# A change to a kernel

A Trainium2 kernel in raw Bass. Each change is traced through the code before it is run; then its result is given, and at the end why.

## The inputs

From the reference program:

~~~python
D_MODEL = 1024
BATCH = 1
SEQ = 256
DEPTH = 2
HEAD_DIM = 64
ROT_DIM = HEAD_DIM // 4
ROPE_THETA = 500000.0
Q_BLOCK = 128
NEG = -1e30
EPS = 1e-6
NSA_HEADS = 8
NSA_GROUPS = 2
NSA_REP = NSA_HEADS // NSA_GROUPS
CMP_LEN = 32
CMP_STRIDE = 16
CMP_HIDDEN = 256
SEL_LEN = 64
SEL_BLOCKS = 16
WINDOW = 512
DSA_HEADS = 8
IDX_HEADS = 8
IDX_DIM = 64
DSA_TOPK = 256
PEER_HEADS = 8
PEER_QDIM = 256
N_KEYS = 128
N_EXPERTS = N_KEYS * N_KEYS
PEER_HALF_TOPK = 16
PEER_TOPK = 16
PEER_TOKEN_BLOCK = 128
PLE_DIM = 256
MIX_A = NSA_HEADS * HEAD_DIM
MIX_B = DSA_HEADS * HEAD_DIM
IN_SIZES = (
    MIX_A,
    6 * NSA_GROUPS * HEAD_DIM,
    3 * NSA_HEADS,
    MIX_B,
    2 * HEAD_DIM,
    IDX_HEADS * IDX_DIM,
    IDX_DIM,
    IDX_HEADS,
    2 * D_MODEL,
)
IN_COLS = sum(IN_SIZES)
kernel_name = 'hybrid_nsa_dsa_peer_ple'
_drawn_inputs = setup_inputs
def setup_inputs(seed: int = 0) -> dict:
    key = jax.random.key(seed)
    ks = jax.random.split(key, 24)
    f32 = jnp.float32
    L = DEPTH
    def nrm(k, shape, scale):
        return jax.random.normal(k, shape, f32) * scale
    def gain(k, shape):
        return 1.0 + 0.05 * jax.random.normal(k, shape, f32)
    offset = jax.random.randint(ks[2], (BATCH, 1), 0, 1024, dtype=jnp.int32)
    positions = offset + jnp.arange(SEQ, dtype=jnp.int32)[None, :]
    return {
        'x': nrm(ks[0], (BATCH, SEQ, D_MODEL), 1.0),
        'p': nrm(ks[1], (DEPTH, BATCH, SEQ, PLE_DIM), 1.0),
        'positions': positions,
        'attn_norm': gain(ks[3], (L, D_MODEL)),
        'w_in': nrm(ks[4], (L, D_MODEL, IN_COLS), D_MODEL ** -0.5),
        'nsa_qk_gain': gain(ks[5], (L, 4, HEAD_DIM)),
        'cmp_pos': nrm(ks[6], (L, 2, CMP_LEN, HEAD_DIM), 0.1),
        'cmp_w1': nrm(ks[7], (L, 2, CMP_LEN * HEAD_DIM, CMP_HIDDEN), (CMP_LEN * HEAD_DIM) ** -0.5),
        'cmp_w2': nrm(ks[8], (L, 2, CMP_HIDDEN, HEAD_DIM), CMP_HIDDEN ** -0.5),
        'dsa_qk_gain': gain(ks[9], (L, 2, HEAD_DIM)),
        'w_branch_a': nrm(ks[10], (L, MIX_A, D_MODEL), MIX_A ** -0.5),
        'w_branch_b': nrm(ks[11], (L, MIX_B, D_MODEL), MIX_B ** -0.5),
        'w_out': nrm(ks[12], (L, D_MODEL, D_MODEL), 0.5 * D_MODEL ** -0.5),
        'ffn_norm': gain(ks[13], (L, D_MODEL)),
        'peer_wq': nrm(ks[14], (L, D_MODEL, PEER_HEADS * PEER_QDIM), D_MODEL ** -0.5),
        'peer_sub_keys': nrm(ks[15], (L, 2, N_KEYS, PEER_QDIM // 2), (PEER_QDIM // 2) ** -0.5),
        'peer_u': nrm(ks[16], (L, N_EXPERTS, D_MODEL), D_MODEL ** -0.5),
        'peer_v': nrm(ks[17], (L, N_EXPERTS, D_MODEL), PEER_HEADS ** -0.5),
        'ple_w': nrm(ks[18], (L, PLE_DIM, D_MODEL), PLE_DIM ** -0.5),
        'ple_gate_w': nrm(ks[19], (L, D_MODEL, D_MODEL), D_MODEL ** -0.5),
        'ple_norm': gain(ks[20], (L, D_MODEL)),
    }
def setup_inputs(seed=0):
    import zlib
    import numpy as np
    out = dict(_drawn_inputs(seed))
    spreads = {}
    factors = {'nsa_qk_gain': 3.166, 'dsa_qk_gain': 2.887}
    for name, (base, spread) in spreads.items():
        noise = np.random.default_rng([zlib.crc32(name.encode()), seed]).standard_normal(out[name].shape)
        drawn = base * np.exp(spread * noise) if base else spread * noise
        out[name] = jnp.asarray(drawn.astype(out[name].dtype))
    for name, factor in factors.items():
        out[name] = (out[name] * factor).astype(out[name].dtype)
    return out
~~~

## The kernel

This version passes the check below. Parts that the changes do not touch are left out, as marked.

~~~python
from contextlib import ExitStack
import concourse.bass as bass
from concourse import mybir
F32 = mybir.dt.float32
F32R = mybir.dt.float32r
BF16 = mybir.dt.bfloat16
I32 = mybir.dt.int32
U32 = mybir.dt.uint32
ALU = mybir.AluOpType
ACT = mybir.ActivationFunctionType
AX = mybir.AxisListType
P = 128
DEPTH, SEQ, D = 2, 256, 1024
NT = SEQ // P
NK = D // P
HD = 64
HEADS = 8
ROT2 = HD // 8
EPS = 1e-6
NEG = -1e30
GONE = -3e38
SCALE = HD ** -0.5
CMP_STRIDE, CMP_LEN, NCMP = 16, 32, 15
CP = 16
TOPK_ROUNDS = 64 // 8
PICKS = 16
NKEYS = 128
PLE = 256
C_NQ, C_KS, C_KW, C_DQ, C_KB, C_IQ, C_IK = 0, 512, 640, 768, 1280, 1344, 1856
C_VS, C_VW, C_CK, C_CV, C_VB, C_NG, C_IW = 1920, 2048, 2176, 2304, 2432, 2496, 2520
ROW = 2528
ROPE_SLOTS, NORM_SLOTS = 30, 21
ROW_BLOCKS = [(b * 512, min(512, ROW - b * 512)) for b in range((ROW + 511) // 512)]
BLK = 1024
B_ROW = 0
B_GATE = B_ROW + 4 * len(ROW_BLOCKS)
B_W1 = B_GATE + 16
B_BR = B_W1 + 8
B_OUT = B_BR + 8
B_WQ = B_OUT + 8
B_EXP = B_WQ + 16
NCHUNK = 128
B_PLEW = B_EXP + 2 * NCHUNK
B_PLEG = B_PLEW + 2
RING = 2
PAIRS = -(-(B_PLEG + 8) // 2)
PAIRS += -PAIRS % RING
ACT_HOTS = (1, 1)
BODY = 2
Q_GA, Q_GF, Q_GAIN, Q_CGAIN = 0, 8, 16, 16 + NORM_SLOTS * HD
Q_POS = Q_CGAIN + HD
Q_W2 = Q_POS + 32
Q_SUB = Q_W2 + 4 * HD
Q_END = Q_SUB + 2 * NKEYS
Q_PT = Q_END
Q_PLEN = Q_PT + 2 * SEQ
NPARAM = Q_PLEN + D
T_NQ, T_DQ, T_IQ, T_KS, T_KW, T_KB, T_IK = 0, 4, 8, 12, 14, 16, 17
T_SRC = [c + 128 * j for c in (C_NQ, C_DQ, C_IQ) for j in range(4)]
ITEMS = [(b, t, hf) for b in range(3) for t in range(NT) for hf in range(2)]
def build(nc, x_in, stream, params, positions, inv_freq, out):
    ctx = ExitStack()
    with ctx:
        def sb(name, shape, dt=F32):
            return ctx.enter_context(nc.sbuf_tensor(name, shape, dt))
        layer_sems = []
        def sem(name, cleared=True):
            s = ctx.enter_context(nc.semaphore(name))
            if cleared:
                layer_sems.append(s)
            return s
        ps = ctx.enter_context(nc.psum_tensor("ps", [P, 8, 512], F32))
        x = sb("x", [P, NT, D])
        hT = sb("hT", [P, NK, SEQ])
        hs = sb("hs", [P, 2, NK * SEQ], F32R)
        split = sb("split", [P, 2, 2, 2, BLK], F32R)
# ... lines 77 to 92 left out
        rest = hT[:, :, :].rearrange("p k t -> p (k t)")
# ... lines 94 to 97 left out
        G = big[:, :].rearrange("p (t i) -> p t i", t=SEQ)
        used = [0]
        def carve(n, *dims, **kw):
            a = big[:, used[0]:used[0] + n]
            used[0] += n
            assert used[0] <= SEQ * NKEYS
            return a.rearrange(*dims, **kw) if dims else a
# ... lines 105 to 110 left out
        Z = carve(2 * 16 * 2 * CP, "p (v j g n) -> p v j g n", v=2, j=16, g=2)
# ... lines 112 to 132 left out
        yT = carve(2 * 4 * SEQ, "p (m k t) -> p m k t", m=2, k=4)
# ... lines 134 to 146 left out
        which = carve(2 * NT * 128, "p (v t h k) -> p v t h k", v=2, t=NT, h=HEADS)
# ... lines 148 to 179 left out
        def bank(b, lo=0, hi=512):
            return ps[:, b, lo:hi]
# ... lines 182 to 187 left out
        pair_free = sem("pair_free", False)
# ... lines 189 to 231 left out
        yT_ready = sem("yT_ready")
# ... lines 233 to 248 left out
        hs_hi = sem("hs_hi")
        hs_lo = sem("hs_lo")
        w_hi = sem("w_hi")
        w_used = sem("w_used")
# ... lines 253 to 262 left out
        pg_ps = sem("pg_ps")
        pg_ready = sem("pg_ready")
        ENGINES = 4
        block = ctx.enter_context(nc.Block())
        @block.sync
        def _(sp):
# ... lines 269 to 273 left out
            with sp.Fori(1, DEPTH * PAIRS // RING) as turn:
                for s in range(RING):
                    need = sp.snap(turn * RING + (s + 1 - RING))
                    src = sp.snap(turn * RING + s)
                    sp.wait_ge(pair_free, need)
                    sp.dma_start(ring[:, s, :, :],
                                 stream[bass.ds(src, 1)].rearrange("o p b c -> p (o b) c")).then_inc(pair_full[s], 16)
            sp.wait_ge(layer_go, DEPTH)
            sp.dma_start(out.rearrange("o (t p) d -> p (o t) d", p=P), x[:, :, :]).then_inc(out_dma, 16)
            sp.wait_ge(out_dma, 16)
        @block.gpsimd
        def _(g):
# ... lines 286 to 307 left out
            with g.Fori(0, DEPTH) as layer:
# ... lines 309 to 323 left out
                g.drain().then_inc(layer_done, 1)
                g.wait_ge(layer_done, layer * ENGINES + ENGINES)
                g.sem_inc(layer_over, 1)
                for s in layer_sems:
# ... lines 328 to 330 left out
        def _(a):
# ... lines 332 to 336 left out
            def norm_squares():
                for t in range(NT):
                    a.activation(junk, x[:, t, :], ACT.Square, accum_out=ss[:, t:t + 1])
                    a.drain()
                a.drain().then_inc(squares, 1)
            def norm_hT(m, b0, gain):
                for j in range(4):
                    a.wait_ge(xT_ps, 4 * m + j + 1)
                    for k in (2 * j, 2 * j + 1):
                        src = bank(b0 + j, (k % 2) * SEQ, (k % 2 + 1) * SEQ)
                        ins = a.activation(hT[:, k, :], src, ACT.Copy,
                                           scale=1.0 if gain is None else par[:, gain + k:gain + k + 1])
                    ins.then_inc(hT_ready, 1)
                    if gain is not None:
                        a.drain()
                        a.activation(hs[:, 0, 2 * j * SEQ:(2 * j + 2) * SEQ], rest[:, 2 * j * SEQ:(2 * j + 2) * SEQ],
                                     ACT.Copy).then_inc(hs_hi, 1)
            with a.Fori(0, DEPTH) as layer:
                mine = params[bass.ds(layer, 1)].rearrange("o p c -> p (o c)")
                a.dma_start(par, mine[:, 0:Q_END]).then_inc(params_in, 16)
                a.dma_start(pT[:, :], mine[:, Q_PT:Q_PLEN]).then_inc(params_in, 16)
                norm_squares()
                turns = PAIRS // RING * 16
                def round_pair(p):
                    a.wait_ge(pair_full[p % RING], layer * turns + 16 * (p // RING + 1))
                    if p >= 2:
                        a.wait_ge(w_used, p - 1)
                    for blk in range(2):
                        a.activation(split[:, p % 2, blk, 0, :], ring[:, p % RING, blk, :], ACT.Copy).then_inc(w_hi, 1)
                round_pair(0)
                round_pair(1)
                a.wait_ge(params_in, 32)
                norm_hT(0, 4, Q_GA)
                for cb, (c0, w) in enumerate(ROW_BLOCKS):
                    round_pair(2 * cb + 2)
                    for t in range(NT):
                        n = cb * NT + t
                        a.wait_ge(row_ps, n + 1)
                        a.activation(rows[:, t, c0:c0 + w], bank(n % 4, 0, w), ACT.Copy).then_inc(row_ready, 1)
                    round_pair(2 * cb + 3)
                a.drain()
# ... lines 378 to 391 left out
                for n in range(9):
                    if n == 4:
                        a.wait_ge(cmp_ps, 3)
                        a.activation(hidT[:, :, :], bank(0, 256, 320).rearrange("p (f c) -> p f c", f=2),
                                     ACT.Copy).then_inc(hid_ready, 1)
                    a.wait_ge(qk_ps, n + 1)
                    a.activation(qkT[:, 2 * n:2 * n + 2, :], bank(4 + n % 4).rearrange("p (s t) -> p s t", s=2),
                                 ACT.Copy).then_inc(qk_ready, 1)
                for t in range(NT):
                    keys = (t + 1) * P
# ... lines 402 to 420 left out
                def exps(i):
                    _, t, _ = ITEMS[i]
                    a.wait_ge(sm_ready, i + 1)
                    if i >= 2:
                        a.wait_ge(pT_ps, i - 1)
                    for h in range(4):
                        ins = a.activation(prob[:, i % 2, h, 0:(t + 1) * P], sm[:, i % 2, h, 0:(t + 1) * P], ACT.Exp,
                                           scale=SCALE, bias=nmax[:, i, h:h + 1], accum_out=sums[:, i, h:h + 1])
                    a.drain().then_inc(prob_ready, 1)
                def copies(i):
                    _, t, _ = ITEMS[i]
                    a.wait_ge(pT_ps, i + 1)
                    if i >= 2:
                        a.wait_ge(o_ps, i - 1)
                    for b in range(t + 1):
                        ins = a.activation(probT[:, i % 2, b, :], bank(4 + b), ACT.Copy)
                    ins.then_inc(pT_ready, 1)
                for i in range(len(ITEMS)):
                    exps(i)
                    if i == 0:
                        a.wait_ge(pcT_ps, 1)
                        a.activation(relu[:, 0:1, :], bank(6, 0, 256).rearrange("p (h s) -> p h s", h=1),
                                     ACT.Copy).then_inc(pcT_ready, 1)
                    if i:
                        copies(i - 1)
                copies(len(ITEMS) - 1)
                for n in range(4):
                    a.wait_ge(yT_ps, n + 1)
                    a.activation(yT[:, n // 2, 2 * (n % 2):2 * (n % 2) + 2, :],
                                 bank(n).rearrange("p (k t) -> p k t", k=2), ACT.Copy).then_inc(yT_ready, 1)
                a.wait_ge(xn_ready, 2)
                norm_squares()
                norm_hT(1, 4, Q_GF)
                def key_copies(h):
                    for t in range(NT):
                        a.wait_ge(ks_ps, h * NT + t + 1)
                        a.activation(keyscore[:, t, 2 * h:2 * h + 2, :],
                                     bank(2 + t, 0, 2 * P).rearrange("p (c n) -> p c n", c=2), ACT.Copy).then_inc(ks_ready, 1)
                for n in range(HEADS):
                    a.wait_ge(q_ps, n + 1)
                    a.activation(qPT[:, 2 * n:2 * n + 2, :], bank(n % 2).rearrange("p (c t) -> p c t", c=2),
                                 ACT.Copy).then_inc(q_ready, 1)
                    if n:
                        key_copies(n - 1)
                key_copies(HEADS - 1)
                first_pair = B_EXP // 2
                def round_block(slot, blk):
                    a.activation(split[:, slot, blk, 0, :], ring[:, slot, blk, :], ACT.Copy).then_inc(hi_ready, 1)
                def gelu(j, acts, weights):
                    a.wait_ge(act_ps, acts)
                    a.wait_ge(wgt_ready, weights)
                    a.activation(act[:, j % 2, :], bank(4 + j % 2, 0, SEQ), ACT.Gelu_apprx_tanh).then_inc(act_ready, 1)
                for p, blks in ((first_pair, (0, 1)), (first_pair + 1, (0,))):
                    a.wait_ge(pair_full[p % RING], layer * turns + 16 * (p // RING + 1))
                    for blk in blks:
                        round_block(p % RING, blk)
                a.wait_ge(gexp_in, 1)
                a.activation(expo[:, :, :, :], expo[:, :, :, :], ACT.Exp).then_inc(gexp_out, 1)
                a.wait_ge(pickT_ps, 1)
                a.activation(pickT[:, 0:2, :], bank(6).rearrange("p (v t) -> p v t", v=2), ACT.Copy).then_inc(pickT_ready, 1)
                a.activation(neg2[:, :], bank(6, SEQ, 2 * SEQ), ACT.Copy, scale=-1.0)
                a.activation(pickT[:, 2, :], bank(7, 0, SEQ), ACT.Copy).then_inc(pickT_ready, 1)
                a.drain()
                a.sem_inc(g_ready, 2)
                def hots(b, step, token):
                    a.wait_ge(g_ps, step + 1)
                    for j in range(4 - ACT_HOTS[b], 4):
                        a.activation(onehot2[:, b, j, :], iota[:, :], ACT.Abs, bias=neg2[:, token(j)])
                    a.drain()
                    for j in range(4 - ACT_HOTS[b], 4):
                        ins = a.activation(onehot2[:, b, j, :], onehot2[:, b, j, :], ACT.Relu, scale=-2.0,
                                           bias=pickT[:, 2, token(j)])
                    ins.then_inc(act_hot_ready, 1)
                def table(b, step, at):
                    a.wait_ge(g_ps, step + 3)
                    a.activation(big[:, at], bank(6 + b), ACT.Copy).then_inc(g_ready, 1)
                hots(0, 0, lambda j: slice(j, j + 1))
                with a.Fori(0, SEQ // 8 - 1) as i:
# ... lines 499 to 507 left out
                with a.Fori(0, NCHUNK // BODY - 1) as i:
                    for j in range(BODY):
                        gelu(j, i * BODY + (j + 1), i * BODY + (j + 1))
                        round_block((first_pair + 1 + j) % RING, 1)
                        slot, step = (first_pair + 2 + j) % RING, (first_pair + 2 + j) // RING
                        a.wait_ge(pair_full[slot], layer * turns + (i * 16 + 16 * (step + 1)))
                        a.wait_ge(wgt_used, i * BODY + (j + 3))
                        round_block(slot, 0)
# ... lines 516 to 520 left out
                for n in range(4):
                    a.activation(pw[:, n // 2, (n % 2) * 512:(n % 2) * 512 + 512], bank(4 + n), ACT.Copy)
                a.drain()
                for t in range(NT):
                    a.activation(junk, pw[:, t, :], ACT.Square, accum_out=psq[:, t:t + 1])
                    a.drain()
                a.drain().then_inc(pw_ready, 1)
                a.wait_ge(xn_ready, 4)
                norm_squares()
                norm_hT(2, 0, None)
                a.wait_ge(pg_ps, 1)
                for n in range(4):
                    a.activation(gate[:, n // 2, (n % 2) * 512:(n % 2) * 512 + 512], bank(4 + n),
                                 ACT.Sigmoid).then_inc(pg_ready, 1)
                a.drain().then_inc(layer_done, 1)
                a.wait_ge(layer_go, layer + 1)
        @block.vector
        def _(v):
# ... lines 539 to 567 left out
            v.wait_ge(consts_pool, 1)
            def rsqrt_mean(step, src, n, meanwhile=()):
                v.tensor_scalar(rms_steps[step], src, 1.0 / n, EPS, ALU.mult, ALU.add).then_inc(rms_in, 1)
                for p in meanwhile:
                    rest_of_pair(p)
                v.wait_ge(rms_out, step + 1)
            def norm_x(m):
                v.wait_ge(squares, m + 1)
                rsqrt_mean((0, 3, 5)[m], ss[:, :], D)
                for t in range(NT):
                    ins = v.tensor_scalar(xn[:, t, :], x[:, t, :], rstd[:, t:t + 1], None, ALU.mult)
                ins.then_inc(xn_ready, 1)
            def rope(lo, hi, c, s, shape):
# ... lines 581 to 591 left out
                v.tensor_tensor(parts[1], hi, s, ALU.mult)
                v.tensor_tensor(parts[2], hi, c, ALU.mult)
                v.tensor_tensor(parts[3], lo, s, ALU.mult)
                v.drain()
                v.tensor_tensor(lo, parts[0], parts[1], ALU.subtract)
                return v.tensor_tensor(hi, parts[2], parts[3], ALU.add)
            def rest_of_hT(m):
                for j in range(4):
                    part = slice(2 * j * SEQ, (2 * j + 2) * SEQ)
                    v.wait_ge(hs_hi, 4 * m + j + 1)
                    v.tensor_tensor(hs[:, 1, part], rest[:, part], hs[:, 0, part].bitcast(F32),
                                    ALU.subtract).then_inc(hs_lo, 1)
            def rest_of(slot, block):
                return v.tensor_tensor(split[:, slot, block, 1, :], ring[:, slot, block, :],
                                       split[:, slot, block, 0, :].bitcast(F32), ALU.subtract)
            def rest_of_pair(p):
                for blk in range(2):
                    v.wait_ge(w_hi, 2 * p + blk + 1)
                    ins = rest_of(p % RING, blk)
                ins.then_inc(pair_free, 1)
            with v.Fori(0, DEPTH) as layer:
                norm_x(0)
                rest_of_pair(0)
                rest_of_hT(0)
                for p in range(1, B_GATE // 2 + 2):
                    rest_of_pair(p)
                v.wait_ge(row_ready, 2 * len(ROW_BLOCKS))
                v.wait_ge(params_in, 32)
# ... lines 620 to 705 left out
                def topk_round():
                    for t in range(NT):
                        v.max(top8[:, t, :], score[:, t, 0:(t + 1) * P])
                    v.drain()
                    for t in range(NT):
                        v.match_replace(score[:, t, 0:(t + 1) * P], top8[:, t, :], score[:, t, 0:(t + 1) * P], GONE)
                    v.drain()
                def dsa_mask():
                    for t in range(NT):
                        keys = (t + 1) * P
                        v.tensor_scalar(dmask[:, t, 0:keys], score[:, t, 0:keys], 0.5 * GONE, NEG, ALU.is_gt, ALU.mult)
                    v.drain()
                    for t in range(NT):
                        keys = (t + 1) * P
                        v.tensor_tensor(dmask[:, t, 0:keys], dmask[:, t, 0:keys], causal[:, SEQ - keys:SEQ], ALU.add)
                    v.drain()
# ... lines 722 to 745 left out
                def weighted(i):
                    b, t, hf = ITEMS[i]
                    v.wait_ge(prob_ready, i + 1)
                    v.reciprocal(coef[:, i, :], sums[:, i, :])
                    v.drain()
                    if b < 2:
                        v.tensor_tensor(coef[:, i, :], coef[:, i, :],
                                        sg[:, t, 8 * (b + 1) + 4 * hf:8 * (b + 1) + 4 * hf + 4], ALU.mult)
                        v.drain()
                    v.wait_ge(o_ps, i + 1)
                    cf = coef[:, i, :].unsqueeze(2).broadcast_to([P, 4, HD])
                    src = bank(6 + i % 2, 0, 256).rearrange("p (h d) -> p h d", h=4)
                    if b == 2:
                        v.tensor_tensor(y[:, 1, t, 256 * hf:256 * hf + 256].rearrange("p (h d) -> p h d", h=4),
                                        src, cf, ALU.mult)
                    else:
                        v.tensor_tensor(o_tmp[:, 0:256].rearrange("p (h d) -> p h d", h=4), src, cf, ALU.mult)
                        v.drain()
                        v.tensor_tensor(y[:, 0, t, 256 * hf:256 * hf + 256], y[:, 0, t, 256 * hf:256 * hf + 256],
                                        o_tmp[:, 0:256], ALU.add)
                    v.drain().then_inc(y_added, 1)
# ... lines 767 to 781 left out
                def compressed_out():
                    for t in range(NT):
                        v.wait_ge(oc_ps, t + 1)
                        v.tensor_tensor(y[:, 0, t, :].rearrange("p (h d) -> p h d", h=HEADS),
                                        bank(4 + t).rearrange("p (h d) -> p h d", h=HEADS),
                                        ccoef[:, t, :].unsqueeze(2).broadcast_to([P, HEADS, HD]), ALU.mult)
                    v.drain().then_inc(y_added, 1)
# ... lines 789 to 794 left out
                    if i == 1:
                        compressed_out()
                    if i >= 2:
                        weighted(i - 2)
                    if i < TOPK_ROUNDS:
                        topk_round()
                weighted(len(ITEMS) - 2)
                weighted(len(ITEMS) - 1)
                v.wait_ge(mg_ready, 8)
                for m in range(NK):
                    v.wait_ge(br_ps, m + 1)
                    v.tensor_tensor(gate_prod[:, 0:SEQ], bank(4 + m % 4, 0, SEQ), gateT[:, m, :], ALU.mult)
                    v.tensor_tensor(gate_prod[:, SEQ:2 * SEQ], bank(4 + m % 4, SEQ, 2 * SEQ), gateT[:, NK + m, :], ALU.mult)
                    v.drain()
                    v.tensor_tensor(mergedT[:, m, :], gate_prod[:, 0:SEQ], gate_prod[:, SEQ:2 * SEQ],
                                    ALU.add)
                    v.drain().then_inc(br_ready, 1)
                v.wait_ge(wo_ps, 1)
                for n in range(4):
                    xs = x[:, n // 2, (n % 2) * 512:(n % 2) * 512 + 512]
                    v.tensor_tensor(xs, bank(n), xs, ALU.add)
                v.drain().then_inc(xn_ready, 1)
                norm_x(1)
                rest_of_hT(1)
                first_pair = B_EXP // 2
                for first, last in ((0, 1), (1, 2), (2, 4), (4, 6), (6, 8)):
                    v.wait_ge(ks_ready, NT * last)
                    both = [(t, c) for t in range(NT) for c in range(2 * first, 2 * last)]
                    heads = [(t, h) for t in range(NT) for h in range(first, last)]
                    hs_ = slice(first, last)
# ... lines 825 to 908 left out
                def weights(j, chunk, acts, used):
                    v.wait_ge(act_ready, acts)
                    v.tensor_tensor(act[:, j % 2, :], act[:, j % 2, :], G[:, :, chunk].squeeze(2), ALU.mult)
                    v.drain()
                    v.wait_ge(wgt_used, used)
                    v.tensor_copy(wgt[:, j % 2, 0, :], act[:, j % 2, :])
                    v.drain()
                    v.tensor_tensor(wgt[:, j % 2, 1, :], act[:, j % 2, :], wgt[:, j % 2, 0, :].bitcast(F32),
                                    ALU.subtract).then_inc(wgt_ready, 1)
                with v.Fori(0, NCHUNK // BODY - 1) as i:
                    for j in range(BODY):
                        weights(j, bass.ds(i * BODY + j, 1), i * BODY + (j + 1), i * BODY + (j + 2))
                        v.wait_ge(hi_ready, i * (2 * BODY) + (2 * j + 4))
                        rest_of((first_pair + 1 + j) % RING, 1).then_inc(pair_free, 1)
                        v.wait_ge(hi_ready, i * (2 * BODY) + (2 * j + 5))
                        rest_of((first_pair + 2 + j) % RING, 0).then_inc(lo_ready, 1)
                weights(0, bass.ds(NCHUNK - 2, 1), NCHUNK - 1, NCHUNK)
                v.wait_ge(hi_ready, 2 * NCHUNK)
                rest_of((first_pair + NCHUNK - 1) % RING, 1).then_inc(pair_free, 1)
                weights(1, bass.ds(NCHUNK - 1, 1), NCHUNK, NCHUNK + 1)
                v.wait_ge(wgt_used, NCHUNK + 3)
                for n in range(4):
                    xs = x[:, n // 2, (n % 2) * 512:(n % 2) * 512 + 512]
                    v.tensor_tensor(xs, bank(n), xs, ALU.add)
                v.drain().then_inc(xn_ready, 1)
                v.wait_ge(pw_ready, 1)
                rsqrt_mean(4, psq[:, :], D)
                norm_x(2)
                v.wait_ge(plen_in, 16)
                for t in range(NT):
                    v.scalar_tensor_tensor(pw[:, t, :], pw[:, t, :], prstd[:, t:t + 1], plen,
                                           ALU.mult, ALU.mult)
                v.drain()
                v.wait_ge(pg_ready, 4)
                for t in range(NT):
# ... lines 944 to 947 left out
                v.drain().then_inc(layer_done, 1)
                v.wait_ge(layer_go, layer + 1)
        @block.tensor
        def _(pe):
            pe.wait_ge(consts_pool, 1)
            pe.wait_ge(consts_dve, 1)
            with pe.Fori(0, DEPTH) as layer:
                turns = PAIRS // RING * 16
                def block_of(n):
                    return ring[:, (n // 2) % RING, n % 2, :]
                def arrive(n):
                    if n % 2 == 0:
                        p = n // 2
                        pe.wait_ge(pair_full[p % RING], layer * turns + 16 * (p // RING + 1))
                owed = [0]
                split_read = [0]
                def settle(ins):
                    if owed[0]:
                        ins.then_inc(pair_free, owed[0])
                        owed[0] = 0
                    elif split_read[0]:
                        ins.then_inc(w_used, split_read[0])
                        split_read[0] = 0
                def norm_T(m, b0):
                    pe.wait_ge(xn_ready, [1, 3, 5][m])
                    for j in range(4):
                        for k in (2 * j, 2 * j + 1):
                            for t in range(NT):
                                ins = pe.transpose(bank(b0 + j, (k % 2) * SEQ + t * P, (k % 2) * SEQ + t * P + P),
                                                   xn[:, t, k * P:(k + 1) * P], ident[:, :])
                                settle(ins)
                        ins.then_inc(xT_ps, 1)
                    pe.wait_ge(hT_ready, 4 * (m + 1))
                PASSES = ((0, 0), (0, 1), (1, 0))
                def columns(out, slot, block):
                    for k in range(NK):
                        for n, (s_, m) in enumerate(PASSES):
                            ins = pe.matmul(out, split[:, slot, block, s_, k * P:(k + 1) * P],
                                            hs[:, m, k * SEQ:(k + 1) * SEQ], start=(k == 0 and n == 0),
                                            stop=(k == NK - 1 and n == 2))
                            settle(ins)
                    return ins
                norm_T(0, 4)
                pe.wait_ge(hs_lo, 4)
                for cb, (c0, w) in enumerate(ROW_BLOCKS):
                    for half in range(2):
                        pe.wait_ge(pair_free, layer * PAIRS + (2 * cb + half + 1))
                        for t in range(NT):
                            n = cb * NT + t
# ... lines 997 to 1009 left out
                def raw_T():
                    pe.wait_ge(cdup_ready, 1)
                    for kv in range(2):
                        for gr in range(2):
                            for t in range(NT):
                                ins = pe.transpose(bank(kv, gr * SEQ + t * P, gr * SEQ + t * P + P),
                                                   cdup[:, t, 2 * kv + gr, :], ident[:, :])
                                settle(ins)
                    ins.then_inc(cmp_ps, 1)
                for c in range(16):
# ... lines 1020 to 1022 left out
                    if c % 2 == 0:
                        pe.wait_ge(pair_free, layer * PAIRS + (blk // 2 + 1))
                    if c % 2 == 0 and c >= 4:
                        pe.wait_ge(mg_ready, c // 2 - 1)
# ... lines 1027 to 1030 left out
                def transposes(n):
                    if n >= 4:
                        pe.wait_ge(qk_ready, n - 3)
                    for s in (2 * n, 2 * n + 1):
                        for t in range(NT):
                            src = rows[:, t, T_SRC[s]:T_SRC[s] + P] if s < T_KS else kdup[:, t, s - T_KS, :]
                            ins = pe.transpose(bank(4 + n % 4, (s % 2) * SEQ + t * P, (s % 2) * SEQ + t * P + P),
                                               src, ident[:, :])
                            settle(ins)
                    ins.then_inc(qk_ps, 1)
                def hidden(kv, b):
                    for j in range(16):
                        if j % 4 == 0:
                            arrive(B_W1 + 4 * kv + j // 4)
                        ins = pe.matmul(ps[0:2 * CP, b, 0:256], Z[:, kv, j, :, :].rearrange("p g n -> p (g n)"),
                                        block_of(B_W1 + 4 * kv + j // 4).rearrange("p (j c) -> p j c", j=4)[:, j % 4, :],
                                        start=(j == 0), stop=(j == 15))
                        settle(ins)
                        if j == 7:
                            ins.then_inc(pair_free, 1)
                    owed[0] += 1
                    ins.then_inc(cmp_ps, 1)
                def hidden_T(kv, b):
                    pe.wait_ge(hid_ready, 2 * kv + 1)
                    for half in range(2):
                        ins = pe.transpose(bank(b, 256 + 32 * half, 288 + 32 * half),
                                           hrow[0:2 * CP, kv, half * P:(half + 1) * P], ident[0:2 * CP, 0:2 * CP])
                        settle(ins)
                    ins.then_inc(cmp_ps, 1)
# ... lines 1060 to 1073 left out
                def side(h):
                    return (h % 2) * HD
# ... lines 1076 to 1113 left out
                def prob_T(i):
                    _, t, _ = ITEMS[i]
                    pe.wait_ge(prob_ready, i + 1)
                    if i == 0:
                        pe.wait_ge(y_added, 1)
                    if i >= 1:
                        pe.wait_ge(pT_ready, i)
                    for b in range(t + 1):
                        for j in range(4):
                            ins = pe.transpose(bank(4 + b, j * P, (j + 1) * P), prob[:, i % 2, j, b * P:(b + 1) * P],
                                               ident[:, :])
                    ins.then_inc(pT_ps, 1)
                def outputs(i):
                    b, t, hf = ITEMS[i]
                    pe.wait_ge(pT_ready, i + 1)
                    if i >= 2:
                        pe.wait_ge(y_added, i)
                    for j in range(4):
                        col = (C_VS + (4 * hf + j) // 4 * HD, C_VW + (4 * hf + j) // 4 * HD, C_VB)[b]
                        for kb in range(t + 1):
                            ins = pe.matmul(bank(6 + i % 2, j * HD, (j + 1) * HD),
                                            probT[:, i % 2, kb, j * P:(j + 1) * P], rows[:, kb, col:col + HD],
                                            start=(kb == 0), stop=(kb == t))
                    ins.then_inc(o_ps, 1)
# ... lines 1138 to 1160 left out
                    m = n // 2
                    for k in (2 * (n % 2), 2 * (n % 2) + 1):
                        for t in range(NT):
                            ins = pe.transpose(bank(n, (k % 2) * SEQ + t * P, (k % 2) * SEQ + t * P + P),
                                               y[:, m, t, k * P:(k + 1) * P], ident[:, :])
                    ins.then_inc(yT_ps, 1)
                pe.wait_ge(yT_ready, 4)
                for m in range(NK):
                    if m >= 4:
                        pe.wait_ge(br_ready, m - 3)
                    for br in range(2):
                        blk = B_BR + 2 * (m // 2) + br
                        if m % 2 == 0:
                            arrive(blk)
                        wv = block_of(blk).rearrange("p (k c) -> p k c", k=4)
                        for k in range(4):
                            ins = pe.matmul(bank(4 + m % 4, br * SEQ, (br + 1) * SEQ),
                                            wv[:, k, (m % 2) * P:(m % 2 + 1) * P], yT[:, br, k, :],
                                            start=(k == 0), stop=(k == 3))
                            settle(ins)
                    ins.then_inc(br_ps, 1)
                    owed[0] += m % 2
                def streamed(blk, b0, left, nk):
                    for k in range(nk):
                        arrive(blk + k)
                        for n in range(4):
                            t = n // 2
                            ins = pe.matmul(bank(b0 + n), left[:, k, t * P:(t + 1) * P],
                                            block_of(blk + k)[:, (n % 2) * 512:(n % 2) * 512 + 512],
                                            start=(k == 0), stop=(k == nk - 1))
                            settle(ins)
                        if k % 2 and k < nk - 1:
                            ins.then_inc(pair_free, 1)
                    owed[0] += 1
                    return ins
                pe.wait_ge(br_ready, NK)
                streamed(B_OUT, 0, mergedT, NK).then_inc(wo_ps, 1)
                norm_T(1, 4)
                sub = par[:, Q_SUB:Q_SUB + 2 * NKEYS].rearrange("p (s n) -> p s n", s=2)
                def key_scores(h):
                    pe.wait_ge(q_ready, h + 1)
                    for t in range(NT):
                        if h:
                            pe.wait_ge(ks_ready, (h - 1) * NT + t + 1)
                        for s in range(2):
                            ins = pe.matmul(bank(2 + t, s * P, (s + 1) * P), qPT[:, 2 * h + s, t * P:(t + 1) * P],
                                            sub[:, s, :], start=True, stop=True)
                            settle(ins)
                        ins.then_inc(ks_ps, 1)
# ... lines 1210 to 1226 left out
                for n in range(4):
                    ins = pe.matmul(bank(n), zero16[:, 0:P], zero16[:, :], start=True, stop=False,
                                    skip_group_check=True)
                    settle(ins)
                first_pair = B_EXP // 2
                def pre_act(b, slot, block):
                    return columns(bank(4 + b, 0, SEQ), slot, block)
                pe.sem_inc(wgt_used, 3)
                pe.wait_ge(hs_lo, 8)
                pe.wait_ge(pair_free, layer * PAIRS + (first_pair + 1))
                for c in range(2):
                    pre_act(c, first_pair % RING, c).then_inc(act_ps, 1)
                pe.wait_ge(picks_ready, 1)
                for w in range(3):
                    for t in range(NT):
# ... lines 1242 to 1255 left out
                def product(b, slot, block, last=False):
                    for n in range(4):
                        t = n // 2
                        for s_, m in PASSES:
                            ins = pe.matmul(bank(n), wgt[:, b, s_, t * P:(t + 1) * P],
                                            split[:, slot, block, m, (n % 2) * 512:(n % 2) * 512 + 512],
                                            start=False, stop=last and s_ == 1, skip_group_check=True)
                    return ins
                def chunk(i, j):
                    slot = (first_pair + 1 + j) % RING
                    pe.wait_ge(lo_ready, i * BODY + (j + 1))
                    pe.wait_ge(wgt_ready, i * BODY + (j + 3))
                    product(j % 2, slot, 0).then_inc(wgt_used, 1)
                    pe.wait_ge(pair_free, layer * PAIRS + (i * BODY + (first_pair + j + 2)))
                    return slot
                with pe.Fori(0, NCHUNK // BODY - 1) as i:
# ... lines 1272 to 1275 left out
                product(0, (first_pair + NCHUNK - 1) % RING, 0).then_inc(wgt_used, 1)
                pe.wait_ge(pair_free, layer * PAIRS + (first_pair + NCHUNK))
                pe.wait_ge(wgt_ready, NCHUNK + 2)
                product(1, (first_pair + NCHUNK - 1) % RING, 1, True).then_inc(wgt_used, 1)
                streamed(B_PLEW, 4, pT[:, :].rearrange("p (k t) -> p k t", k=2), 2).then_inc(pw_ps, 1)
                norm_T(2, 0)
                pe.wait_ge(pw_ready, 1)
                streamed(B_PLEG, 4, hT, NK).then_inc(pg_ps, 1)
                for p in range((B_PLEG + 8) // 2, PAIRS):
                    pe.wait_ge(pair_full[p % RING], layer * turns + 16 * (p // RING + 1))
                    owed[0] += 1
                pe.drain().then_inc(pair_free, owed[0])
                pe.drain().then_inc(layer_done, 1)
                pe.wait_ge(layer_go, layer + 1)
def _stream(i):
    import numpy as np
    blocks = np.zeros((DEPTH, PAIRS * 2, P, BLK), np.float32)
    w_in = i["w_in"]
    cuts = [(0, 512), (512 + 256, 512 + 384), (512 + 512, 512 + 640), (1304, 1816), (1816, 1880), (1944, 2456),
            (2456, 2520), (512 + 384, 512 + 512), (512 + 640, 512 + 768), (512, 640), (640, 768), (1880, 1944),
            (1280, 1304), (2520, 2528)]
    for l in range(DEPTH):
        b = blocks[l]
        rows = np.concatenate([w_in[l][:, lo:hi] for lo, hi in cuts], axis=1).reshape(4, 2, P, ROW)
        for cb, (c0, w) in enumerate(ROW_BLOCKS):
            v = b[B_ROW + 4 * cb:B_ROW + 4 * cb + 4].reshape(4, P, 2, 512)
            v[:, :, :, :w] = rows[:, :, :, c0:c0 + w].transpose(0, 2, 1, 3)
        def columns(w):
            return w.reshape(NK, P, -1, P).transpose(2, 1, 0, 3).reshape(-1, P, BLK)
        b[B_GATE:B_GATE + 16] = columns(w_in[l][:, 2528:])
        for v in range(2):
            b[B_W1 + 4 * v:B_W1 + 4 * v + 4] = i["cmp_w1"][l][v].reshape(4, 4, P, 256).transpose(0, 2, 1, 3).reshape(4, P, BLK)
        for m, name in enumerate(("w_branch_a", "w_branch_b")):
            b[B_BR + m:B_BR + 8:2] = i[name][l].reshape(4, P, 4, 256).transpose(2, 1, 0, 3).reshape(4, P, BLK)
        b[B_OUT:B_OUT + 8] = i["w_out"][l].reshape(8, P, D)
        b[B_WQ:B_WQ + 16] = columns(i["peer_wq"][l])
        u = i["peer_u"][l].reshape(NCHUNK, P, NK, P).transpose(0, 3, 2, 1).reshape(NCHUNK, P, BLK)
        v = i["peer_v"][l].reshape(NCHUNK, P, D)
        e = b[B_EXP:B_EXP + 2 * NCHUNK]
        e[0:2] = u[0:2]
        e[2:254:2], e[3:254:2] = v[0:126], u[2:128]
        e[254:256] = v[126:128]
        b[B_PLEW:B_PLEW + 2] = i["ple_w"][l].reshape(2, P, D)
        b[B_PLEG:B_PLEG + 8] = i["ple_gate_w"][l].reshape(8, P, D)
    return np.ascontiguousarray(blocks.reshape(DEPTH * PAIRS, 2, P, BLK).transpose(0, 2, 1, 3))
# ... lines 1321 to 1337 left out
def kernel(**inputs):
# ... lines 1339 to 1356 left out
    args = [nc.dram_tensor(n, a.shape, mybir.dt.from_np(a.dtype), kind="ExternalInput").ap() for n, a in arrays.items()]
    o = nc.dram_tensor("out_0", (1, SEQ, D), F32, kind="ExternalOutput").ap()
# ... lines 1359 to 1362 left out
~~~

## The check

Each version is built for the chip and then run in the instruction-level simulator with its race detector on. The run must end, and the outputs must be finite and agree with the reference within bounds. A version can fail by a data race, a semaphore race, a deadlock, NaN or inf, wrong values, a read of memory that it has not written, or a refusal by the build. The simulator fills memory that was never written with NaN and refuses most reads of bytes that still belong to an earlier tile.

## Change 1, to the kernel above

~~~diff
--- before.py
+++ after.py
@@ -43,6 +43,7 @@
 B_PLEW = B_EXP + 2 * NCHUNK
 B_PLEG = B_PLEW + 2
 RING = 2
+SPLIT_PAIRS = [*range(B_W1 // 2), *range(B_BR // 2, B_OUT // 2), *range(B_PLEG // 2, B_PLEG // 2 + 4)]
 PAIRS = -(-(B_PLEG + 8) // 2)
 PAIRS += -PAIRS % RING
 ACT_HOTS = (1, 1)
@@ -347,10 +348,9 @@
                         ins = a.activation(hT[:, k, :], src, ACT.Copy,
                                            scale=1.0 if gain is None else par[:, gain + k:gain + k + 1])
                     ins.then_inc(hT_ready, 1)
-                    if gain is not None:
-                        a.drain()
-                        a.activation(hs[:, 0, 2 * j * SEQ:(2 * j + 2) * SEQ], rest[:, 2 * j * SEQ:(2 * j + 2) * SEQ],
-                                     ACT.Copy).then_inc(hs_hi, 1)
+                    a.drain()
+                    a.activation(hs[:, 0, 2 * j * SEQ:(2 * j + 2) * SEQ], rest[:, 2 * j * SEQ:(2 * j + 2) * SEQ],
+                                 ACT.Copy).then_inc(hs_hi, 1)
             with a.Fori(0, DEPTH) as layer:
                 mine = params[bass.ds(layer, 1)].rearrange("o p c -> p (o c)")
                 a.dma_start(par, mine[:, 0:Q_END]).then_inc(params_in, 16)
@@ -359,8 +359,9 @@
                 turns = PAIRS // RING * 16
                 def round_pair(p):
                     a.wait_ge(pair_full[p % RING], layer * turns + 16 * (p // RING + 1))
-                    if p >= 2:
-                        a.wait_ge(w_used, p - 1)
+                    q = SPLIT_PAIRS.index(p)
+                    if q >= 2:
+                        a.wait_ge(w_used, q - 1)
                     for blk in range(2):
                         a.activation(split[:, p % 2, blk, 0, :], ring[:, p % RING, blk, :], ACT.Copy).then_inc(w_hi, 1)
                 round_pair(0)
@@ -443,11 +444,19 @@
                                      ACT.Copy).then_inc(pcT_ready, 1)
                     if i:
                         copies(i - 1)
+                    if i in (6, 8):
+                        round_pair(B_BR // 2 + (i - 6) // 2)
                 copies(len(ITEMS) - 1)
                 for n in range(4):
                     a.wait_ge(yT_ps, n + 1)
                     a.activation(yT[:, n // 2, 2 * (n % 2):2 * (n % 2) + 2, :],
                                  bank(n).rearrange("p (k t) -> p k t", k=2), ACT.Copy).then_inc(yT_ready, 1)
+                    a.drain()
+                    a.activation(hs[:, 0, 2 * n * SEQ:(2 * n + 2) * SEQ],
+                                 yT[:, n // 2, 2 * (n % 2):2 * (n % 2) + 2, :].rearrange("p k t -> p (k t)"),
+                                 ACT.Copy).then_inc(hs_hi, 1)
+                for p in range(B_BR // 2 + 2, B_OUT // 2):
+                    round_pair(p)
                 a.wait_ge(xn_ready, 2)
                 norm_squares()
                 norm_hT(1, 4, Q_GF)
@@ -527,7 +536,10 @@
                 a.drain().then_inc(pw_ready, 1)
                 a.wait_ge(xn_ready, 4)
                 norm_squares()
+                round_pair(B_PLEG // 2)
                 norm_hT(2, 0, None)
+                for p in range(B_PLEG // 2 + 1, B_PLEG // 2 + 4):
+                    round_pair(p)
                 a.wait_ge(pg_ps, 1)
                 for n in range(4):
                     a.activation(gate[:, n // 2, (n % 2) * 512:(n % 2) * 512 + 512], bank(4 + n),
@@ -595,18 +607,18 @@
                 v.drain()
                 v.tensor_tensor(lo, parts[0], parts[1], ALU.subtract)
                 return v.tensor_tensor(hi, parts[2], parts[3], ALU.add)
-            def rest_of_hT(m):
+            def rest_of_hT(m, src=rest):
                 for j in range(4):
                     part = slice(2 * j * SEQ, (2 * j + 2) * SEQ)
                     v.wait_ge(hs_hi, 4 * m + j + 1)
-                    v.tensor_tensor(hs[:, 1, part], rest[:, part], hs[:, 0, part].bitcast(F32),
+                    v.tensor_tensor(hs[:, 1, part], src[:, part], hs[:, 0, part].bitcast(F32),
                                     ALU.subtract).then_inc(hs_lo, 1)
             def rest_of(slot, block):
                 return v.tensor_tensor(split[:, slot, block, 1, :], ring[:, slot, block, :],
                                        split[:, slot, block, 0, :].bitcast(F32), ALU.subtract)
             def rest_of_pair(p):
                 for blk in range(2):
-                    v.wait_ge(w_hi, 2 * p + blk + 1)
+                    v.wait_ge(w_hi, 2 * SPLIT_PAIRS.index(p) + blk + 1)
                     ins = rest_of(p % RING, blk)
                 ins.then_inc(pair_free, 1)
             with v.Fori(0, DEPTH) as layer:
@@ -798,8 +810,11 @@
                         weighted(i - 2)
                     if i < TOPK_ROUNDS:
                         topk_round()
+                    if i in (8, 10):
+                        rest_of_pair(B_BR // 2 + (i - 8) // 2)
                 weighted(len(ITEMS) - 2)
                 weighted(len(ITEMS) - 1)
+                rest_of_hT(1, yT.rearrange("p m k t -> p (m k t)"))
                 v.wait_ge(mg_ready, 8)
                 for m in range(NK):
                     v.wait_ge(br_ps, m + 1)
@@ -809,13 +824,15 @@
                     v.tensor_tensor(mergedT[:, m, :], gate_prod[:, 0:SEQ], gate_prod[:, SEQ:2 * SEQ],
                                     ALU.add)
                     v.drain().then_inc(br_ready, 1)
+                    if m in (1, 3):
+                        rest_of_pair(B_BR // 2 + 2 + m // 2)
                 v.wait_ge(wo_ps, 1)
                 for n in range(4):
                     xs = x[:, n // 2, (n % 2) * 512:(n % 2) * 512 + 512]
                     v.tensor_tensor(xs, bank(n), xs, ALU.add)
                 v.drain().then_inc(xn_ready, 1)
                 norm_x(1)
-                rest_of_hT(1)
+                rest_of_hT(2)
                 first_pair = B_EXP // 2
                 for first, last in ((0, 1), (1, 2), (2, 4), (4, 6), (6, 8)):
                     v.wait_ge(ks_ready, NT * last)
@@ -934,6 +951,10 @@
                 v.wait_ge(pw_ready, 1)
                 rsqrt_mean(4, psq[:, :], D)
                 norm_x(2)
+                rest_of_pair(B_PLEG // 2)
+                rest_of_hT(3)
+                for p in range(B_PLEG // 2 + 1, B_PLEG // 2 + 4):
+                    rest_of_pair(p)
                 v.wait_ge(plen_in, 16)
                 for t in range(NT):
                     v.scalar_tensor_tensor(pw[:, t, :], pw[:, t, :], prstd[:, t:t + 1], plen,
@@ -1164,22 +1185,24 @@
                             ins = pe.transpose(bank(n, (k % 2) * SEQ + t * P, (k % 2) * SEQ + t * P + P),
                                                y[:, m, t, k * P:(k + 1) * P], ident[:, :])
                     ins.then_inc(yT_ps, 1)
-                pe.wait_ge(yT_ready, 4)
+                pe.wait_ge(hs_lo, 8)
                 for m in range(NK):
                     if m >= 4:
                         pe.wait_ge(br_ready, m - 3)
                     for br in range(2):
                         blk = B_BR + 2 * (m // 2) + br
-                        if m % 2 == 0:
-                            arrive(blk)
-                        wv = block_of(blk).rearrange("p (k c) -> p k c", k=4)
+                        if m % 2 == 0 and br == 0:
+                            pe.wait_ge(pair_free, layer * PAIRS + (blk // 2 + 1))
                         for k in range(4):
-                            ins = pe.matmul(bank(4 + m % 4, br * SEQ, (br + 1) * SEQ),
-                                            wv[:, k, (m % 2) * P:(m % 2 + 1) * P], yT[:, br, k, :],
-                                            start=(k == 0), stop=(k == 3))
-                            settle(ins)
+                            for q, (s_, p_) in enumerate(PASSES):
+                                at = k * 256 + (m % 2) * P
+                                ins = pe.matmul(bank(4 + m % 4, br * SEQ, (br + 1) * SEQ),
+                                                split[:, blk // 2 % 2, br, s_, at:at + P],
+                                                hs[:, p_, (4 * br + k) * SEQ:(4 * br + k + 1) * SEQ],
+                                                start=(k == 0 and q == 0), stop=(k == 3 and q == 2))
+                                settle(ins)
                     ins.then_inc(br_ps, 1)
-                    owed[0] += m % 2
+                    split_read[0] += m % 2
                 def streamed(blk, b0, left, nk):
                     for k in range(nk):
                         arrive(blk + k)
@@ -1192,6 +1215,20 @@
                         if k % 2 and k < nk - 1:
                             ins.then_inc(pair_free, 1)
                     owed[0] += 1
+                    return ins
+                def streamed_parts(blk, b0, left):
+                    for k in range(NK):
+                        if k % 2 == 0:
+                            pe.wait_ge(pair_free, layer * PAIRS + ((blk + k) // 2 + 1))
+                        for n in range(4):
+                            t = n // 2
+                            for q, (s_, m) in enumerate(PASSES):
+                                at = k * SEQ + t * P
+                                ins = pe.matmul(bank(b0 + n), left[:, s_, at:at + P],
+                                                split[:, (blk + k) // 2 % 2, k % 2, m, (n % 2) * 512:(n % 2) * 512 + 512],
+                                                start=(k == 0 and q == 0), stop=(k == NK - 1 and q == 2))
+                                settle(ins)
+                        split_read[0] += k % 2
                     return ins
                 pe.wait_ge(br_ready, NK)
                 streamed(B_OUT, 0, mergedT, NK).then_inc(wo_ps, 1)
@@ -1232,7 +1269,7 @@
                 def pre_act(b, slot, block):
                     return columns(bank(4 + b, 0, SEQ), slot, block)
                 pe.sem_inc(wgt_used, 3)
-                pe.wait_ge(hs_lo, 8)
+                pe.wait_ge(hs_lo, 12)
                 pe.wait_ge(pair_free, layer * PAIRS + (first_pair + 1))
                 for c in range(2):
                     pre_act(c, first_pair % RING, c).then_inc(act_ps, 1)
@@ -1280,11 +1317,11 @@
                 streamed(B_PLEW, 4, pT[:, :].rearrange("p (k t) -> p k t", k=2), 2).then_inc(pw_ps, 1)
                 norm_T(2, 0)
                 pe.wait_ge(pw_ready, 1)
-                streamed(B_PLEG, 4, hT, NK).then_inc(pg_ps, 1)
+                pe.wait_ge(hs_lo, 16)
+                streamed_parts(B_PLEG, 4, hs).then_inc(pg_ps, 1)
                 for p in range((B_PLEG + 8) // 2, PAIRS):
                     pe.wait_ge(pair_full[p % RING], layer * turns + 16 * (p // RING + 1))
-                    owed[0] += 1
-                pe.drain().then_inc(pair_free, owed[0])
+                    pe.sem_inc(pair_free, 1)
                 pe.drain().then_inc(layer_done, 1)
                 pe.wait_ge(layer_go, layer + 1)
 def _stream(i):
~~~

### Trace

1. The diff in order.
- `SPLIT_PAIRS`: pairs 0..17, 22..25, 167..170. Blocks: B_GATE 20, B_W1 36, B_BR 44, B_OUT 52, B_WQ 60, B_EXP 76, B_PLEW 332, B_PLEG 334, PAIRS 172.
- `norm_hT`: writes `hs` and increments `hs_hi` for m=2 too.
- `round_pair`: `w_used` is counted by the index q.
- ACT attention loop: pairs 22 and 23 rounded at i=6 and 8; then `hs` from `yT`, pairs 24 and 25.
- ACT tail: pairs 167..170 rounded.
- `rest_of_hT` gains a source; `rest_of_pair` indexes `w_hi` by q.
- Vector: pairs 22, 23 at i=8, 10; `yT` remainders; 24, 25 after m=1, 3; `rest_of_hT(2)` for the FFN; 167..170 and `rest_of_hT(3)` in the tail.
- PE: branch matmuls read `split` and `hs`; new `streamed_parts`; `hs_lo` waits become 8, 12, 16; tail frees pair 171 by `sem_inc`.

2. Operands. Branch: stationary `split[..., at:at+P]`, at = k*256 + (m%2)*128, largest 896, within 1024. Moving `hs[:, p_, (4*br+k)*SEQ ...]`, at most 7*256+256 = 2048, the size of `hs`. Both are F32R in SBUF, and the output is 256 columns of one bank. In `streamed_parts`, `left[:, s_, k*256+t*128]` and 512 columns of `split` fill one bank. The three passes are high-high, high-low, low-high; `start` is true only on the first of each group. The two groups sharing bank 4+m%4 run one after the other on disjoint columns, so the second clear comes after the first group has finished. Legal.

3. `hs` counts. `hs_hi` gets 4 from norm 0, 4 from the `yT` copies, 4 from norm 1, 4 from norm 2. The vector waits 4*m+j+1 with m = 0, 1, 2, 3 match, and PE waits 4, 8, 12, 16 match `hs_lo`. For n=2 the `yT` source is `yT[:, 1, 0:2]`, which is flat k index 4, matching part 4*256. ACT drains between writing `yT` and reading it, and `hs_hi` follows both, so the vector read of `yT` is ordered.

4. Branch pairs, `w_used`. q=18 (pair 22, slot 0) waits 17, covering pair 16, the last user of slot 0. q=19 waits 18, covering pair 17. The settling of the gate reads is in omitted lines. q=20 waits 19: `split_read[0] += m % 2` after m=1, settled by the first matmul of m=2. That matmul waits `pair_free` 24, which the vector gives at i=10. q=21 waits 20, settled by the first matmul of m=4, which needs `pair_free` 25 and `br_ready` 1.

5. Is there a cycle there? The vector after m=1 waits for ACT's pair 24, which needs the first m=2 matmul; that needs nothing later from the vector. After m=3 it waits for pair 25, which needs the first m=4 matmul; `br_ready` 1 and pair 24 are already given. m=6 needs `pair_free` 26, given after m=3. For the attention loop, ACT rounds 22 at i=6 and the vector uses it at i=8; 23 at i=8 and used at i=10. No cycle appears.

6. `pair_free` is incremented by PE, the vector and, for the first expert pair, GpSimd, so its totals identify pairs only if these engines' increments are ordered. At the first changed border, PE frees 18..21 (the last through `owed`, settled by the first compressed-score matmul) and the vector frees 22 at i=8, after `weighted(6)` waited `o_ps` 7. The compressed work precedes those outputs, since `compressed_out` sits at i=1; part of that PE code is left out. At the next border, PE frees 26 only after `pe.wait_ge(br_ready, NK)`, and `br_ready` 8 follows the vector's frees of 24 and 25. Ordered.

7. Slot reuse before pair 167. ACT overwrites `split` slot 1, last read by `product(1, 1, 1, True)`. ACT comes after `a.wait_ge(xn_ready, 4)`, and the vector gave that after `wgt_used` NCHUNK+3, so all products are done. q=22 waits 21 and q=23 waits 22, both already reached (22 with the first `B_OUT` matmul). q=24 waits 23 and q=25 waits 24, each for the pair two before. `w_hi` 45 is first met by pair 167. These close.

8. The tail border in `pair_free`, layer 0. After the experts the count is 166 (pairs 0..165). `streamed(B_PLEW, 4, ..., 2)` has nk=2, so `if k % 2 and k < nk - 1` never fires; it only does `owed[0] += 1`. The increment for pair 166 therefore rides on the first transpose of `norm_T(2, 0)`, after `pe.wait_ge(xn_ready, 5)`.
The vector gives `xn_ready` 5 at the end of `norm_x(2)` and next runs `rest_of_pair(B_PLEG // 2)`, which ends in `ins.then_inc(pair_free, 1)` for pair 167.

9. Does anything order those two increments? The vector's needs `w_hi` 46 from ACT's `round_pair(167)`. That needs `pair_full[1]` at 16*84, whose DMA waits need = 167+1-2 = 166, already met without pair 166's free. It also needs `w_used` 21, long reached. ACT places it before `norm_hT(2, 0, None)`, so it does not wait `xT_ps` either. `pw_ps` and `pw_ready` order the PLEW matmuls, but not the later transpose carrying the increment. In the other direction, PE's transpose waits only `xn_ready` 5, given before the vector's increment. The two are unordered.

10. Who waits on the value between? Sync, for pair 168: `sp.wait_ge(pair_free, need)` with need = 168+1-2 = 167. From 166, either PE's increment for 166 or the vector's for 167 meets it. Before the change PE owned all frees after 165, so 167 could only mean pair 166. In layer 1 every number shifts by 172 and the same occurs.

11. Does the early pass also damage bytes? Pair 168 lands in ring slot 0, last read by the PLEW matmuls. Those completed before `pw_ps`, and the vector's increment comes after `pw_ready` if ACT waits `pw_ps` in the omitted lines. So the data is probably safe. PE waits 168 for pair 167 and needs both increments. The defect is in the semaphore's meaning, not the values.

12. Remaining tail. `rest_of_hT(3)` waits `hs_hi` 13..16 from `norm_hT(2)`, which needs PE's transposes, so the vector's free of 168 follows pair 166's increment. `streamed_parts` waits 168..171; ACT's pair 169 needs `w_used` 23, settled by the first k=2 matmul, which needs only 169. PE's `sem_inc` for 171 follows its wait for 171, so it is ordered after the vector. The last `split_read` stays unsettled: `w_used` ends at 25 and the largest wait is 24. No hang.

13. Ranking. Arithmetic, shapes, slot reuse and progress hold on the printed lines. The one fault is present on every schedule as a missing order: Sync's wait for 167 can be met by two different engines' unordered increments of `pair_free`. The race detector should report a semaphore race in the tail of layer 0. Left-out lines could only matter if they ordered PE's first transpose with pair 167's free, and the printed sequence around both leaves little room.

Verdict before the run: it fails with a semaphore race (chance of passing: 10 in 100).

### Result

The version failed with a semaphore race.

~~~text
SemaphoreRace: SP (I-4134) waits for semaphore $107 pair_free >= 167, which can be met by DVE (I-2105) (incremented it to 167) and also by PE (I-3980) (incremented it to 168): on hardware the wait may pass after either.
~~~

## Trying a fix

Steps 8 to 10 found this: Sync's `pair_free >= 167` is met by DVE's increment for pair 167 or PE's for pair 166, which reached 168. The repair here puts PE's first; waiting on `hs_hi` before `rest_of_pair(B_PLEG // 2)` supplies that without another semaphore.

~~~diff
--- before.py
+++ after.py
@@ -952,6 +952,6 @@
                 rsqrt_mean(4, psq[:, :], D)
                 norm_x(2)
+                rest_of_hT(3)
                 rest_of_pair(B_PLEG // 2)
-                rest_of_hT(3)
                 for p in range(B_PLEG // 2 + 1, B_PLEG // 2 + 4):
                     rest_of_pair(p)
~~~

`rest_of_hT(3)` waits `hs_hi` 13, which follows `xT_ps` 9 and so the first transpose of `norm_T(2, 0)`, the one that frees pair 166. Pair 167 is then freed second. No cycle arises: the transposes and ACT's `hs` copies need neither `pair_free` 168 nor `rest_of_pair(167)`. Counts and memory are unchanged. The remaining risk is a hidden fault at the attention border, where PE code is left out, or in the values. Chance of passing: 83 in 100.

The patched version passed the check.

The patched version passed in the simulator and was not run on a chip. The run confirms that the missing order was the fault and that the new place of `rest_of_pair` closes no cycle. The patch cures it with somewhat more order than needed: pair 167 now waits for all four parts of `rest_of_hT(3)`, where the first would do. An alternative that was not tried is for PE to free pair 166 after its last PLEW read and before it raises `pw_ps`; it would rest on ACT waiting for `pw_ps` in lines left out.

## Why change 1 failed

Where every increment is 1, as here, an increment that a wait did not count is safe only when ordered after the wait or after the increments that it counted. Before the change PE gave both frees, in program order. The patch relies on PE's order too: matmuls complete in program order by the Trainium skill's TensorE page.

On a chip harm is unlikely. Pair 168 overwrites slot 0, last read by the PLEW matmuls. The vector frees 167 only after `pw_ready`, which follows those matmuls if ACT waits `pw_ps` in lines left out. PE's wait for 168 needs both increments. Not run on a chip.

The trace in hindsight. The forecast was right, and steps 8 to 10 decided it. Recounted and holding: 166 frees before the tail, `w_hi` 46, `pair_full[1]` at 16*84, `w_used` ending at 25. The patched version's pass shows for the simulator what steps 3, 5, 7 and 12 argued: no deadlock and no race on `split` or `hs`. Steps 4, 6 and 11 leaned on left-out lines for the gate settling, the compressed work and the `pw_ps` wait. The trace named no second fault, and none showed.

To carry over. When frees on a shared counting semaphore move from one engine to another, check at each handover that the old owner's last increment, including one deferred onto a later instruction, is ordered before the new owner's first, or that every wait which counts the old owner's increment and not the new owner's has passed before the new owner's comes.
